# Attention output gain moved ahead of the transpose: a broadcast gain row loaded by DMA into the shared `side` scratch, with single-instruction high and low evacuations of the transposed tiles

A Trainium2 kernel in raw Bass, reviewed for correctness before it was run.

## The reference

~~~python
import jax, jax.numpy as jnp
from jax import lax
import numpy as np
D_MODEL = 1024
BATCH = 1
SEQ = 256
DEPTH = 2
N_META = 16
D_ATTN = D_MODEL // 2
D_RNN = D_MODEL - D_ATTN
N_HEADS = 8
QK_NOPE = 64
QK_ROPE = 32
QK_HEAD = QK_NOPE + QK_ROPE
V_HEAD = D_ATTN // N_HEADS
Q_LORA = 384
KV_LORA = 256
ROPE_BASE = 10000.0
N_RNN_BLOCKS = 8
RNN_BLOCK = D_RNN // N_RNN_BLOCKS
CONV_W = 4
LRU_C = 8.0
D_FF = 2816
N_EXPERTS = 8
TOP_K = 2
D_FF_EXPERT = 1408
Q_BLOCK = 128
EPS = 1e-6
N_DENSE = (DEPTH + 1) // 2
N_MOE = DEPTH // 2
SPLITS = (Q_LORA, Q_LORA + KV_LORA, Q_LORA + KV_LORA + QK_ROPE, Q_LORA + KV_LORA + QK_ROPE + D_RNN)
D_IN = Q_LORA + KV_LORA + QK_ROPE + 2 * D_RNN
kernel_name = "hymba_mla_rglru_moe_trunk"
def rmsnorm(x, g):
    xf = x.astype(jnp.float32)
    y = xf * lax.rsqrt(jnp.mean(xf * xf, axis=-1, keepdims=True) + EPS)
    return (y * g.astype(jnp.float32)).astype(x.dtype)
def rope_tables(pos):
    inv_freq = ROPE_BASE ** (-jnp.arange(0, QK_ROPE, 2, dtype=jnp.float32) / QK_ROPE)
    ang = pos.astype(jnp.float32)[..., None] * inv_freq
    return jnp.cos(ang), jnp.sin(ang)
def apply_rope(x, cos, sin):
    xf = x.astype(jnp.float32)
    x1, x2 = xf[..., : QK_ROPE // 2], xf[..., QK_ROPE // 2:]
    c, s = cos[:, :, None, :], sin[:, :, None, :]
    return jnp.concatenate([x1 * c - x2 * s, x2 * c + x1 * s], axis=-1).astype(x.dtype)
def causal_block_attention(q, k, v):
    T = q.shape[1]
    bounds = sorted(set([0, N_META] + list(range(N_META + Q_BLOCK, T, Q_BLOCK)) + [T]))
    scale = QK_HEAD ** -0.5
    outs = []
    for s, e in zip(bounds[:-1], bounds[1:]):
        sc = jnp.einsum('bqhd,bkhd->bhqk', q[:, s:e], k[:, :e]).astype(jnp.float32) * scale
        mask = jnp.arange(e)[None, :] <= jnp.arange(s, e)[:, None]
        p = jax.nn.softmax(jnp.where(mask, sc, -1e30), axis=-1)
        outs.append(jnp.einsum('bhqk,bkhd->bqhd', p.astype(v.dtype), v[:, :e]))
    return jnp.concatenate(outs, axis=1)
def mla_mixer(cq, ckv, kr, cos, sin, q_norm_g, w_uq, kv_norm_g, w_ukv, q_head_g, k_head_g):
    B, T, _ = cq.shape
    q = (rmsnorm(cq, q_norm_g) @ w_uq).reshape(B, T, N_HEADS, QK_HEAD)
    kv = (rmsnorm(ckv, kv_norm_g) @ w_ukv).reshape(B, T, N_HEADS, QK_NOPE + V_HEAD)
    k_nope, v = kv[..., :QK_NOPE], kv[..., QK_NOPE:]
    k = jnp.concatenate([k_nope, jnp.broadcast_to(kr[:, :, None, :], (B, T, N_HEADS, QK_ROPE))], axis=-1)
    q = rmsnorm(q, q_head_g)
    k = rmsnorm(k, k_head_g)
    q = jnp.concatenate([q[..., :QK_NOPE], apply_rope(q[..., QK_NOPE:], cos, sin)], axis=-1)
    k = jnp.concatenate([k[..., :QK_NOPE], apply_rope(k[..., QK_NOPE:], cos, sin)], axis=-1)
    o = causal_block_attention(q, k, v)
    return o.reshape(B, T, D_ATTN)
def _lin_combine(left, right):
    a_l, b_l = left
    a_r, b_r = right
    return a_l * a_r, a_r * b_l + b_r
def rglru_mixer(xr, gate, conv_w, conv_b, w_a, b_a, w_i, b_i, lam):
    B, T, _ = xr.shape
    xp = jnp.pad(xr, ((0, 0), (CONV_W - 1, 0), (0, 0)))
    xc = conv_b + xp[:, 0:T] * conv_w[0]
    for j in range(1, CONV_W):
        xc = xc + xp[:, j:j + T] * conv_w[j]
    xb = xc.reshape(B, T, N_RNN_BLOCKS, RNN_BLOCK)
    r = jax.nn.sigmoid(jnp.einsum('btnc,ncd->btnd', xb, w_a).reshape(B, T, D_RNN) + b_a)
    i = jax.nn.sigmoid(jnp.einsum('btnc,ncd->btnd', xb, w_i).reshape(B, T, D_RNN) + b_i)
    log_a = -LRU_C * r.astype(jnp.float32) * jax.nn.softplus(-lam.astype(jnp.float32))
    a = jnp.exp(log_a)
    mult = jnp.sqrt(-jnp.expm1(2.0 * log_a))
    b = mult * i.astype(jnp.float32) * xc.astype(jnp.float32)
    _, h = lax.associative_scan(_lin_combine, (a, b), axis=1)
    return h.astype(xr.dtype) * jax.nn.gelu(gate, approximate=True)
def swiglu(x, w_g, w_u, w_d):
    return (jax.nn.silu(x @ w_g) * (x @ w_u)) @ w_d
def moe_swiglu(x, w_router, w_g, w_u, w_d):
    B, T, D = x.shape
    xt = x.reshape(-1, D)
    logits = (xt @ w_router).astype(jnp.float32)
    top_val, top_idx = lax.top_k(logits, TOP_K)
    top_w = jax.nn.softmax(top_val, axis=-1)
    gates = jnp.sum(jax.nn.one_hot(top_idx, N_EXPERTS, dtype=jnp.float32) * top_w[..., None], axis=1)
    gates = gates.astype(x.dtype)
    out = jnp.zeros_like(xt)
    for e in range(N_EXPERTS):
        h = jax.nn.silu(xt @ w_g[e]) * (xt @ w_u[e])
        out = out + (gates[:, e:e + 1] * h) @ w_d[e]
    return out.reshape(B, T, D)
def setup_inputs(seed: int = 0) -> dict:
    key = jax.random.key(seed)
    ks = iter(jax.random.split(key, 40))
    def nrm(shape, fan_in):
        return jax.random.normal(next(ks), shape, jnp.float32) * (fan_in ** -0.5)
    def gain(shape):
        return 1.0 + 0.02 * jax.random.normal(next(ks), shape, jnp.float32)
    def bias(shape):
        return 0.02 * jax.random.normal(next(ks), shape, jnp.float32)
    x = jax.random.normal(next(ks), (BATCH, SEQ, D_MODEL), jnp.float32)
    start = jax.random.randint(next(ks), (BATCH, 1), 0, 1024, dtype=jnp.int32)
    positions = (start + jnp.arange(SEQ, dtype=jnp.int32)[None, :]).astype(jnp.int32)
    meta_tokens = jax.random.normal(next(ks), (N_META, D_MODEL), jnp.float32)
    u = jax.random.uniform(next(ks), (DEPTH, D_RNN), jnp.float32, 0.9, 0.999)
    s = u ** (1.0 / LRU_C)
    lru_lambda = jnp.log(s) - jnp.log1p(-s)
    return {
        "x": x,
        "positions": positions,
        "meta_tokens": meta_tokens,
        "norm_mix_g": gain((DEPTH, D_MODEL)),
        "w_in": nrm((DEPTH, D_MODEL, D_IN), D_MODEL),
        "q_norm_g": gain((DEPTH, Q_LORA)),
        "w_uq": nrm((DEPTH, Q_LORA, N_HEADS * QK_HEAD), Q_LORA),
        "kv_norm_g": gain((DEPTH, KV_LORA)),
        "w_ukv": nrm((DEPTH, KV_LORA, N_HEADS * (QK_NOPE + V_HEAD)), KV_LORA),
        "q_head_g": gain((DEPTH, QK_HEAD)),
        "k_head_g": gain((DEPTH, QK_HEAD)),
        "conv_w": nrm((DEPTH, CONV_W, D_RNN), CONV_W),
        "conv_b": bias((DEPTH, D_RNN)),
        "w_a": nrm((DEPTH, N_RNN_BLOCKS, RNN_BLOCK, RNN_BLOCK), RNN_BLOCK),
        "b_a": bias((DEPTH, D_RNN)),
        "w_i": nrm((DEPTH, N_RNN_BLOCKS, RNN_BLOCK, RNN_BLOCK), RNN_BLOCK),
        "b_i": bias((DEPTH, D_RNN)),
        "lru_lambda": lru_lambda,
        "attn_out_g": gain((DEPTH, D_ATTN)),
        "rnn_out_g": gain((DEPTH, D_RNN)),
        "w_out": nrm((DEPTH, D_MODEL, D_MODEL), D_MODEL),
        "norm_ffn_g": gain((DEPTH, D_MODEL)),
        "ffn_w_gate": nrm((N_DENSE, D_MODEL, D_FF), D_MODEL),
        "ffn_w_up": nrm((N_DENSE, D_MODEL, D_FF), D_MODEL),
        "ffn_w_down": nrm((N_DENSE, D_FF, D_MODEL), D_FF),
        "router_w": nrm((N_MOE, D_MODEL, N_EXPERTS), D_MODEL),
        "moe_w_gate": nrm((N_MOE, N_EXPERTS, D_MODEL, D_FF_EXPERT), D_MODEL),
        "moe_w_up": nrm((N_MOE, N_EXPERTS, D_MODEL, D_FF_EXPERT), D_MODEL),
        "moe_w_down": nrm((N_MOE, N_EXPERTS, D_FF_EXPERT, D_MODEL), D_FF_EXPERT),
    }
def reference(x, positions, meta_tokens, norm_mix_g, w_in, q_norm_g, w_uq, kv_norm_g, w_ukv,
              q_head_g, k_head_g, conv_w, conv_b, w_a, b_a, w_i, b_i, lru_lambda,
              attn_out_g, rnn_out_g, w_out, norm_ffn_g, ffn_w_gate, ffn_w_up, ffn_w_down,
              router_w, moe_w_gate, moe_w_up, moe_w_down):
    B = x.shape[0]
    meta = jnp.broadcast_to(meta_tokens[None].astype(x.dtype), (B, N_META, D_MODEL))
    h = jnp.concatenate([meta, x], axis=1)
    meta_pos = jnp.broadcast_to(jnp.arange(N_META, dtype=jnp.int32)[None, :], (B, N_META))
    pos_full = jnp.concatenate([meta_pos, positions.astype(jnp.int32) + N_META], axis=1)
    cos, sin = rope_tables(pos_full)
    for l in range(DEPTH):
        u = rmsnorm(h, norm_mix_g[l])
        proj = u @ w_in[l]
        cq, ckv, kr, xr, gt = jnp.split(proj, SPLITS, axis=-1)
        att = mla_mixer(cq, ckv, kr, cos, sin, q_norm_g[l], w_uq[l], kv_norm_g[l], w_ukv[l],
                        q_head_g[l], k_head_g[l])
        rnn = rglru_mixer(xr, gt, conv_w[l], conv_b[l], w_a[l], b_a[l], w_i[l], b_i[l], lru_lambda[l])
        mix = jnp.concatenate([rmsnorm(att, attn_out_g[l]), rmsnorm(rnn, rnn_out_g[l])], axis=-1)
        h = h + mix @ w_out[l]
        u = rmsnorm(h, norm_ffn_g[l])
        if l % 2 == 0:
            j = l // 2
            h = h + swiglu(u, ffn_w_gate[j], ffn_w_up[j], ffn_w_down[j])
        else:
            j = l // 2
            h = h + moe_swiglu(u, router_w[j], moe_w_gate[j], moe_w_up[j], moe_w_down[j])
    return h[:, N_META:]
_drawn_inputs = setup_inputs
def setup_inputs(seed=0):
    import zlib
    import numpy as np
    out = dict(_drawn_inputs(seed))
    spreads = {}
    factors = {'q_norm_g': 4.028,
     'q_head_g': 3.503,
     'k_head_g': 3.426,
     'b_a': 8.0,
     'b_i': 6.374,
     'norm_ffn_g': 2.725}
    for name, (base, spread) in spreads.items():
        noise = np.random.default_rng([zlib.crc32(name.encode()), seed]).standard_normal(out[name].shape)
        drawn = base * np.exp(spread * noise) if base else spread * noise
        out[name] = __import__('jax').numpy.asarray(drawn.astype(out[name].dtype))
    for name, factor in factors.items():
        out[name] = (out[name] * factor).astype(out[name].dtype)
    return out
~~~

## The kernel before

This version passed the check below.

Parts that the change does not touch are left out, as marked.

~~~python
import concourse.bass as bass
from concourse import mybir
from concourse.alu_op_type import AluOpType as ALU
from contextlib import ExitStack, contextmanager
import numpy as np
F32 = mybir.dt.float32
F32R = mybir.dt.float32r
I32 = mybir.dt.int32
U32 = mybir.dt.uint32
ACT = mybir.ActivationFunctionType
AX = mybir.AxisListType
P = 128
D = 1024
KD = D // P
SEQ, NMETA = 256, 16
T = SEQ + NMETA
DEPTH = 2
DH2 = D // 2
CH = DH2 // P
NH, NOPE, ROPE = 8, 64, 32
QKH = NOPE + ROPE
VH = DH2 // NH
QL, KVL = 384, 256
QC, KVC = QL // P, KVL // P
D_IN = QL + KVL + ROPE + 2 * DH2
CONV = 4
FF = 2816
FC = FF // P
NE, FE = 8, 1408
FEC = FE // P
EPS = 1e-6
TILES = [(0, NMETA), (NMETA, P), (NMETA + P, P)]
RAW = 4
SLOT = 3072
SPL = 4
PIECE = 1536
GC = 256
HALF_A = 6 * P
HALF_B = FE - HALF_A
C_ID, C_LT = 0, P
C_MASK = 2 * P
C_IOTA = C_MASK + T
C_E8 = C_IOTA + 2 * P
C_ROT = C_E8 + NE
C_FREQ = C_ROT + P
C_PAIR = C_FREQ + 1
C_QR = C_PAIR + 6
C_KR = C_QR + 8
C_LATQ, C_LATK = C_KR + 4, C_KR + 5
C_OWN = C_LATK + 1
C_TOK = C_OWN + ROPE
C_LAST = C_TOK + 2
C_ALL = C_LAST + 2
def constants():
# ... lines 55 to 66 left out
    c[:, C_FREQ] = np.tile(freq, 2 * P // ROPE)
# ... lines 68 to 76 left out
ROWS = {}
# ... lines 78 to 83 left out
NROWS = _n
def columns(inputs):
    c = np.zeros((P, P), np.float32)
    for name, (first, per) in ROWS.items():
        a = inputs["q_head_g" if name == "q_rope_g" else name]
        if name == "q_rope_g":
            c[:, first:first + DEPTH] = np.tile(a[:, NOPE:QKH], (1, P // ROPE)).T
# ... lines 91 to 94 left out
    return c
def tokens_last(inputs):
    rows = np.concatenate([inputs["meta_tokens"].reshape(NMETA, D), inputs["x"].reshape(SEQ, D)])
    return np.ascontiguousarray(rows.T.reshape(KD, P, T).transpose(1, 0, 2))
def tiles(l):
    return (0, 1, 2) if l < DEPTH - 1 else (1, 2)
def first_token(l):
# ... lines 102 to 126 left out
class Chain:
    def __init__(self, eng, sem):
        self.eng, self.sem, self.base, self.n = eng, sem, 0, 0
    def link(self, ins):
        ins.then_inc(self.sem, 1)
        self.n += 1
        self.eng.wait_ge(self.sem, self.base + self.n)
# ... lines 134 to 141 left out
PER_MIX = 12
PARTS = 4
MIX_SPLIT = 23
XR0 = QL + KVL + ROPE
W_IN_COLS = [(0, QL), (QL, KVL + ROPE), (XR0, GC), (XR0 + GC, GC), (XR0 + DH2, GC), (XR0 + DH2 + GC, GC)]
CHUNK_OF_IN = [0, 1, 2, 3, 6, 7]
UQ, UKV, WO = 4, 5, 8
W_IN_PIECES = [(0, m * P, P) for m in range(QC)] + [(1, 0, P), (1, P, P), (1, KVL + ROPE - QKH, QKH)]
W_IN_PIECES += [(j, m * P, P) for j in range(2, 6) for m in range(2)]
IN_BLOCKS = [("q", c) for c in range(QC)] + [("kv", 0), ("kv", 1), ("kr", 0)]
IN_BLOCKS += [("xr", c) for c in range(CH)] + [("gt", c) for c in range(CH)]
NB = len(IN_BLOCKS)
N_IN = NB - QC + PARTS
ATTENTION = [[("gt", 1), ("scores", 0), ("scores", 1), ("scores", 2), ("gt", 2), ("gt", 3), ("meta", 0),
              ("values", 0), ("values", 1), ("values", 2)],
             [("gt", 1), ("scores", 1), ("scores", 2), ("gt", 2), ("gt", 3), ("values", 1), ("values", 2)]]
OUT_BANK = (7, 4, 5)
VAR_AT = 8
AHEAD = 2
WARM = 5
P_BANK = (6, 7, 2)
GT_BANK = (6, 5, 4, 7)
N_FF = 2 * (FF // GC) + KD
# ... lines 165 to 250 left out
PER_EXPERT = 12
EP = 2 * PER_EXPERT
W0 = SPL
PAIRS = NE // 2
XB, XH = (3, 2), (2, 2)
TURN_A, TURN_B = ((1, 4, 1), (0, 2, 2)), ((1, 4, 2), (0, 1, 3))
META = NH
# ... lines 258 to 269 left out
ROWS_DONE = {}
# ... lines 271 to 273 left out
MIXHI = [0, CH * (len(tiles(0)) + 1)]
def build(nc, ins, out):
    pl = plan_blocks()
    B = pl.blocks
    positions = ins["positions"]
    with ExitStack() as ctx:
        def sem(name):
            return ctx.enter_context(nc.semaphore(name))
        def sb(name, shape, dt=F32, to=ctx):
            return to.enter_context(nc.sbuf_tensor(name, shape, dt))
        ps = ctx.enter_context(nc.psum_tensor("ps", [P, 8, 512], F32))
# ... lines 285 to 291 left out
        other = ExitStack()
        side = sb("side", [P, 4, DH2], to=other)
        other.close()
        uhi = sb("uhi", [P, KD, T], F32R)
        ulo = sb("ulo", [P, KD, T], F32R)
        one = sb("one", [P, 1])
        mhalf = sb("mhalf", [P, 1])
        rnv = sb("rnv", [P, 3])
        rnr = sb("rnr", [P, 3])
        rnd = sb("rnd", [P, 3])
        cosT = sb("cosT", [P, T])
        sinT = sb("sinT", [P, T])
        rt = sb("rt", [P, 3, NH])
        rv = sb("rv", [P, 5])
        gdiag = sb("gdiag", [P, 2, CH, P])
        hba = sb("hba", [P, DEPTH * CH])
        hbi = sb("hbi", [P, DEPTH * CH])
        gqk = sb("gqk", [P, DEPTH])
        sp4 = sb("sp4", [P, DEPTH * CH])
        spt = sb("spt", [P, 4, DEPTH * CH])
        small = sb("small", [P, 3, 5, NH])
        eps = sb("eps", [P, 1])
        rr = sb("rr", [P, T])
        rsb = sb("rsb", [P, T])
        nsp4 = sb("nsp4", [P, DEPTH * CH])
        scr = sb("scr", [P, 32])
        rw = sb("rw", [P, KD, NE])
        mixer = ExitStack()
        xr = sb("xr", [P, CH, T + CONV - 1], to=mixer)
        gt = sb("gt", [P, CH, T], to=mixer)
        xc = sb("xc", [P, CH, T], to=mixer)
        ta = sb("ta", [P, CH, T], to=mixer)
        tb = sb("tb", [P, CH, T], to=mixer)
        kr = sb("kr", [P, 3, T], to=mixer)
        qT = sb("qT", [P, NH, T], to=mixer)
        kT = sb("kT", [P, NH, T], to=mixer)
        vt = sb("vt", [P, 3, DH2], to=mixer)
        other = ExitStack()
        ksq = sb("ksq", [P, NH, T], to=other)
        other.close()
        mx = sb("mx", [P, 2, CH, T], F32R, to=mixer)
        latent = ExitStack()
        cq = sb("cq", [P, QC, T], to=latent)
        ckv = sb("ckv", [P, KVC, T], to=latent)
        latent.close()
        pT = sb("pT", [P, 3, 2 * P], to=mixer)
        osb = sb("osb", [P, 2, DH2], to=mixer)
        pm = kr[:, :, :].rearrange("p a t -> p (a t)")[:, DH2:DH2 + 2 * P].rearrange("p (a n) -> p a n", a=2)
        ckvm = osb[:, 1, P:P + KVC * P].rearrange("p (k n) -> p k n", k=KVC)
        mixer.close()
        other = ExitStack()
        rnh = sb("rnh", [P, CH, T + CONV - 1], F32R, to=other)
        rnl = sb("rnl", [P, CH, T], F32R, to=other)
        other.close()
        dense = ExitStack()
# ... lines 347 to 372 left out
        gsel = sb("gsel", [P, 2, 2, 8], F32R, to=moe)
        slotg = sb("slotg", [P, 2, 3], to=moe)
        sloti = sb("sloti", [P, 2], I32, to=moe)
        slot2 = sb("slot2", [P, 2], I32, to=moe)
        xeh = sb("xeh", [P, KD, 2, P], F32R, to=moe)
        xel = sb("xel", [P, KD, 2, P], F32R, to=moe)
        sg = sb("sg", [P, HALF_A], to=moe)
        act1 = sb("act1", [P, HALF_A], to=moe)
        hact = sb("hact", [P, FE], to=moe)
        heh = sb("heh", [P, FEC, P], F32R, to=moe)
        hel = sb("hel", [P, FEC, P], F32R, to=moe)
        ysb = sb("ysb", [P, 2, D], to=moe)
        moe.close()
        landed = [sem(f"landed{n}") for n in range(RAW)]
        hi_done = sem("hi_done")
        lo_done = sem("lo_done")
        w_used = sem("w_used")
        filled = sem("filled")
        emptied = [sem(f"emptied{b}") for b in range(8)]
        x_in = [sem(f"x{n}_in") for n in range(PARTS)]
        first_in = [sem(f"first{n}_in") for n in range(PARTS - 1)]
        part_used = sem("part_used")
        con_in = sem("con_in")
        vec_in = sem("vec_in")
        pos_in = sem("pos_in")
        rw_in = sem("rw_in")
        gdiag_in = sem("gdiag_in")
        out_done = sem("out_done")
        zeroed = sem("zeroed")
        ready0 = sem("ready0")
        vec_done = sem("vec_done")
        hba_done = sem("hba_done")
        h_done = sem("h_done")
        nsq_done = sem("nsq_done")
        uhi_done = sem("uhi_done")
        ulo_done = sem("ulo_done")
        u_done = sem("u_done")
        squares = sem("squares")
        rows_root = sem("rows_root")
        rows_done = sem("rows_done")
        var_done = sem("var_done")
        rstd_done = sem("rstd_done")
        rsb_done = sem("rsb_done")
        cq_raw = sem("cq_raw")
        lat_done = sem("lat_done")
        krg_done = sem("krg_done")
        krsq_done = sem("krsq_done")
        xc_done = sem("xc_done")
        ti_done = sem("ti_done")
        th_done = sem("th_done")
        s_done = sem("s_done")
        decay_done = sem("decay_done")
        root_done = sem("root_done")
        v0_done = sem("v0_done")
        spread_done = sem("spread_done")
# ... lines 428 to 486 left out
        ident = con[:, C_ID:C_ID + P]
        def col(name, l, k=0, rows=slice(0, P)):
            first, per = ROWS[name]
            n = first + l * per + k
# ... lines 491 to 498 left out
        FFB = B["ff0", 0].order
# ... lines 500 to 543 left out
        scores = [u32, u32[:, :, NMETA:], ksq]
        def osb_of(t):
            return osb[0:TILES[t][1], t % 2, :] if t else side[0:TILES[t][1], 0, :]
        def mix_in(kk, rows):
# ... lines 548 to 562 left out
        def _(sp):
# ... lines 564 to 568 left out
            def mixer_loads(l):
                pieces = {0: 4, 1: 7, 2: 9, 3: 11, 6: 13, 7: 15, 8: 17, 9: 19, 10: 21, 11: 23}
                for j in range(PER_MIX):
# ... lines 572 to 588 left out
                    if not l and not j:
                        for m in range(PARTS):
                            v = slice(2 * m, 2 * m + 2)
                            if m:
                                sp.dma_start(hT[:, v, :], ins["tokens"][:, v, :]).then_inc(x_in[m], 16)
                            sp.dma_start(slot_of(n, k, c)[:, v, :], src[:, v, :])                              .then_inc(landed[n % RAW] if m == PARTS - 1 else first_in[m], 16)
                    else:
                        sp.dma_start(slot_of(n, k, c), src).then_inc(landed[n % RAW], 16)
                    if not l and j == 1:
                        sp.dma_start(con[:, :], ins["constants"]).then_inc(con_in, 16)
                        sp.dma_start(posi[:, :], positions.to_broadcast([P, SEQ])).then_inc(pos_in, 16)
                    if j == 3:
                        if l:
# ... lines 602 to 604 left out
                        for kind, name in enumerate(("w_a", "w_i")):
                            for s in range(2):
                                r = slice(64 * s, 64 * s + 64)
                                sp.dma_start(gdiag[r, kind, :, r],
                                             ins[name][l].rearrange("(c s) a b -> s a c b", s=2)[s]).then_inc(gdiag_in, 16)
            gsrc = [ins[n][0].rearrange("(k p) c -> p k c", p=P) for n in ("ffn_w_gate", "ffn_w_up")]
            dsrc = ins["ffn_w_down"][0].rearrange("(k p) c -> p k c", p=P)
            mixer_loads(0)
            sp.dma_start(rw[:, :, :], ins["router_w"][0].rearrange("(k p) e -> p k e", p=P)).then_inc(rw_in, 16)
            for j in range(2):
                n = FF0 + j
# ... lines 616 to 657 left out
        def _(pool):
# ... lines 659 to 718 left out
            for l in range(DEPTH):
# ... lines 720 to 754 left out
                pool.wait_ge(rn_power, 2 * l + 1)
                pool.tensor_tensor(rnd[:, :], rnv[:, :], rnr[:, :], ALU.mult).then_inc(rn_power, 1)
                average_power(2)
                if l:
# ... lines 759 to 798 left out
        def _(act):
            chain = Chain(act, a_link)
            marks = [0]
            def mark(func=ACT.Copy):
                marks[0] += 1
                return act.activation(scr[:, marks[0] - 1:marks[0]], one[:, :], func)
            def settle():
                chain.link(mark())
            act.dma_start(hT[:, 0:2, :], ins["tokens"][:, 0:2, :]).then_inc(x_in[0], 16)
            act.dma_start(vec[:, :], ins["columns"]).then_inc(vec_in, 16)
            act.wait_ge(ready0, 1)
            mark()
            def split(s, land, src, i=0, chunks=0):
# ... lines 812 to 817 left out
                elif s >= SPL:
# ... lines 819 to 821 left out
                    else:
                        act.wait_ge(filled, piece_used(s - SPL) + 2 * chunks * i)
                act.activation(placed(whi, s, src), src, ACT.Copy).then_inc(hi_done, 1)
            def mix(l, *js):
                for j in js:
                    split(SPLIT0[l] + j, *mix_piece(l, j))
            def ff(c, i=0, chunks=0):
                split(FFS0 + c, *ff_piece(c), i, chunks)
            def take(b, dst, func=ACT.Copy, rows=slice(0, P), cols=slice(0, T), done=None, i=0, **kw):
                act.wait_ge(filled, b.ready(i))
                act.activation(dst, bank(b, rows, cols), func, **kw).then_inc(emptied[b.bank], 1)
            def chunk(phase, c, c0, split_it=True):
                act.wait_ge(h_done, KD * phase + c + 1)
                l, g = divmod(phase, 2)
                if split_it:
                    act.activation(uhi[:, c, c0:T], hT[:, c, c0:T], ACT.Copy,
                                   scale=col(("norm_mix_g", "norm_ffn_g")[g], l, c)).then_inc(uhi_done, 1)
                dst = u32 if split_it else qT
                act.activation(dst[:, c, c0:T], hT[:, c, c0:T], ACT.Square).then_inc(nsq_done, 1)
            def root_all(b, dst, n, done):
                act.wait_ge(filled, b.ready())
                act.activation(dst, bank(b), ACT.Sqrt, bias=eps[:, :], scale=1.0 / n).then_inc(emptied[b.bank], 1)
                act.wait_ge(emptied[b.bank], b.before + 1)
                mark().then_inc(done, 1)
# ... lines 846 to 851 left out
            def first_high(c):
                act.wait_ge(x_in[c // 2], 16)
                act.activation(uhi[:, c, :], hT[:, c, :], ACT.Copy, scale=col("norm_mix_g", 0, c)).then_inc(uhi_done, 1)
            def first_squares(cs):
                for c in cs:
                    act.activation(u32[:, c, :], hT[:, c, :], ACT.Square).then_inc(nsq_done, 1)
            def tables():
                act.wait_ge(angle, 1)
# ... lines 860 to 862 left out
                act.wait_ge(splus, 1)
                act.activation(spt[:, 1, :], spt[:, 0, :], ACT.Exp, scale=-1.0).then_inc(splus_e, 1)
            def w(e, p, *js):
                for j in js:
                    land, piece = expert_piece(in_turn(e, j))
                    split(MOES0 + j + EP * NE * p, land + PER_EXPERT * NE * p, piece, e, PER_EXPERT)
            def tokens_high(hf):
                for t in range(2):
                    b = B["ut", t, hf]
                    act.wait_ge(filled, b.ready())
                    v = slice(t * D + hf * 512, t * D + hf * 512 + 512)
                    act.activation(uhi[:, :, :].rearrange("p k t -> p (k t)")[:, v], ps[:, b.bank, :], ACT.Copy)                       .then_inc(tok_hi, 1)
            act.wait_ge(vec_in, 16)
            for m in range(PARTS):
# ... lines 877 to 881 left out
            for l in range(DEPTH):
# ... lines 883 to 890 left out
                for k, (name, c) in enumerate(IN_BLOCKS[:NB - CH]):
                    if (name, c) == ("xr", 2):
                        root_rows(B[l, "latss"], 2 * ROPE)
                    if name == "xr" and c == 0:
                        act.wait_ge(cq_raw, 6 * l + 6)
                        act.activation(u32[:, 0:QC, :], cq[:, :, :], ACT.Square).then_inc(squares, 1)
                        act.activation(u32[:, QC:QC + KVC, :], ckv[:, :, :], ACT.Square).then_inc(squares, 1)
                        act.activation(kr[NOPE:QKH, 2, :], kr[NOPE:QKH, 0, :], ACT.Square).then_inc(krsq_done, 1)
                    mix(l, *later(k))
                    if (name, c) == ("xr", 1):
# ... lines 901 to 903 left out
                def query_ropes():
                    for j in range(2):
                        b = B[l, "qro", j]
                        act.wait_ge(filled, b.ready())
                        act.activation(ksq[:, 4 + j, :], bank(b), ACT.Copy, scale=col("q_rope_g", l))
                        act.activation(u32[:, 4 + j, :], bank(b), ACT.Square).then_inc(emptied[b.bank], 1)
                def pairs(name, dst, sq, js):
                    for j in js:
                        b = B[l, name, j]
                        act.wait_ge(filled, b.ready())
                        for i in range(2):
                            act.activation(dst[0:NOPE, 2 * j + i, :], bank(b, slice(NOPE * i, NOPE * (i + 1))), ACT.Copy)
                        act.activation(sq[:, j, :], bank(b), ACT.Square).then_inc(emptied[b.bank], 1)
                query_ropes()
                pairs("qn", qT, u32, range(2))
# ... lines 919 to 948 left out
                act.wait_ge(s_done, l + 1)
                act.activation(ta[:, :, :], ta[:, :, :], ACT.Sqrt, scale=0.25).then_inc(root_done, 1)
                root_rows(B[l, "qkss"], P)
                for t in range(3):
# ... lines 953 to 959 left out
                q.then_inc(emptied[b.bank], 1)
                mark().then_inc(qscale_done, 1)
                mark(ACT.Exp)
                def gate_square(c):
                    act.wait_ge(gt_done, CH * l + c + 1)
                    act.activation(ta[:, c, :], gt[:, c, :], ACT.Square).then_inc(gsq_done, 1)
                def gate_tanh(c):
                    act.wait_ge(ginner, CH * l + c + 1)
                    act.activation(ta[:, c, :], ta[:, c, :], ACT.Tanh, scale=0.7978845608028654).then_inc(gtanh, 1)
                def rnn_square(c):
                    act.wait_ge(rnn_done, CH * l + c + 1)
                    act.activation(ta[:, c, :], xc[:, c, :], ACT.Square).then_inc(squares, 1)
                def exponential(t, h):
                    lead, n = TILES[t]
                    keys = lead + n
                    act.activation(scores[t][0:n, h, 0:keys], scores[t][0:n, h, 0:keys], ACT.Exp,
                                   bias=small[0:n, t, 1, h:h + 1], accum_out=small[0:n, t, 2, h:h + 1]).then_inc(exp_done, 1)
                def turned(t, h):
                    b = B[l, "p", t, h]
                    act.wait_ge(filled, b.ready())
                    if h >= 3:
                        act.wait_ge(pv_done, SUMS0[l, t] + h - 2)
                    act.activation(pT[:, h % 3, 0:t * P], ps[:, b.bank, 0:t * P], ACT.Copy).then_inc(emptied[b.bank], 1)
                def out_high(t):
                    lead, n = TILES[t]
                    b = B[l, "ot", t]
                    act.wait_ge(filled, b.ready())
                    for c in range(CH):
                        act.activation(mx[:, 0, c, lead:lead + n], ps[:, b.bank, c * P:c * P + n], ACT.Copy,
                                       scale=col("attn_out_g", l, c)).then_inc(mixhi, 1)
                def rn_high(c):
                    act.wait_ge(rnn_done, CH * l + c + 1)
                    act.activation(rnh[:, c, c0:T], xc[:, c, c0:T], ACT.Copy, scale=col("rnn_out_g", l, c)).then_inc(mixhi, 1)
                def exponentials(t, after=None):
                    act.wait_ge(sc_done, len(tiles(0)) * l + tiles(l).index(t) + 1)
                    for h in range(NH):
                        exponential(t, h)
                        if after is not None:
                            after(h)
                tl = tiles(l)
                def between(h):
                    if h == 3:
                        gate_tanh(0)
                    if h == 5:
                        gate_square(1)
                def out_squares(t):
                    n = TILES[t][1]
                    b = B[l, "o", t]
                    act.wait_ge(emptied[b.bank], b.before + 1)
                    act.activation(side[0:n, t + 1, :], osb_of(t), ACT.Square,
                                   accum_out=small[0:n, t, 4, 1:2]).then_inc(osq_done, 1)
                mix(l, N_IN)
                act.wait_ge(b_done, l + 1)
                gate_square(0)
                if l == 0:
                    exponentials(0)
                exponentials(1)
                exponentials(2, between)
                gate_tanh(1)
                mix(l, N_IN + 1)
                gate_square(2)
                gate_square(3)
                turned(1, 1)
                gate_tanh(2)
                turned(1, 3)
                gate_tanh(3)
                turned(1, 5)
                rn_high(0)
                turned(1, 7)
                rn_high(1)
                mix(l, N_IN + 2)
                turned(2, 1)
                rnn_square(0)
                rnn_square(1)
                turned(2, 3)
                rn_high(2)
                rnn_square(2)
                turned(2, 5)
                rn_high(3)
                rnn_square(3)
                turned(2, 7)
                if l == 0:
                    out_squares(0)
                out_squares(1)
                mix(l, N_IN + 3)
                out_squares(2)
# ... lines 1046 to 1059 left out
                if l == 0:
                    ff(KD - 1 - SPL)
                    mark(ACT.Sqrt)
                    act.wait_ge(n2_filled, 1)
                    act.activation(rsb[:, :], ps[:, 4, 0:T], ACT.Copy).then_inc(n2_part, 1)
                    act.wait_ge(n2_filled, 2)
                    act.activation(rsb[:, :], ps[:, 4, 0:T], ACT.Sqrt, bias=eps[:, :], scale=1.0 / (ROPE * D)).then_inc(n2_root, 1)
                    def tanh_gate(k):
                        act.wait_ge(gs_done, k)
                        act.activation(tff[:, :, :], gsf[:, :, :], ACT.Tanh, scale=0.5).then_inc(sgff, 1)
                    with act.Fori(0, 5) as i:
                        for g in range(2):
# ... lines 1072 to 1077 left out
                            act.wait_ge(aff_done, 2 * i + g + 1)
                            act.activation(ahi[:, bass.ds(4 * i + 2 * g, 2), :], aff[:, :, :], ACT.Copy).then_inc(ahi_done, 1)
                    ff(44)
                    ff(45)
# ... lines 1082 to 1084 left out
                    act.wait_ge(aff_done, 11)
                    act.activation(ahi[:, 20:22, :], aff[:, :, :], ACT.Copy).then_inc(ahi_done, 1)
                    for m in range(KD):
                        if m < KD - 2:
# ... lines 1089 to 1095 left out
            def experts(p):
                e0 = NE * p
                base = [XB[b] * NE * p for b in range(2)]
                def tokens(low, i):
                    for b in range(4):
                        act.wait_ge(xg_full, 8 * PAIRS * p + 4 * low + b + 1 + 8 * i)
                        act.activation((xel if low else xeh)[:, 2 * b:2 * b + 2, :, :],
                                       ps[:, b, :].rearrange("p (k h n) -> p k h n", k=2, h=2), ACT.Copy).then_inc(xg_free, 1)
                def result(e, side, early=False):
                    act.wait_ge(w_used, W0 + EP * (e + e0 + 1))
                    act.wait_ge(slot_done, e + e0 + 1)
                    if p or not early:
                        act.wait_ge(scattered, 16 * (e + e0 - 1))
                    act.activation(ysb[:, side, :], ps[:, 4:6, :].rearrange("p b n -> p (b n)"), ACT.Copy,
                                   scale=slotg[:, side, 0:1]).then_inc(y_done, 1)
                def expert(e, half, gathers, more, first=False):
                    n0 = [base[bk] + XB[bk] * e for bk in range(2)]
                    used = W0 + EP * (e + e0)
                    def sigmoid(hf, width):
                        act.wait_ge(w_used, used + 8 * hf + 4)
                        act.wait_ge(slot_done, e + e0 + 1)
                        act.activation(sg[:, 0:2 * width].rearrange("p (b n) -> p b n", b=2), ps[:, 0:2, 0:width],
                                       ACT.Tanh, scale=slotg[:, half, 1:2]).then_inc(sg_done, 1)
                    def turned(k0, bks):
                        for bk, cnt, blk in bks:
                            act.wait_ge(xr_full[bk], n0[bk] + blk)
                            act.activation(heh[:, k0:k0 + cnt, :], ps[:, 6 + bk, 0:cnt * P].rearrange("p (k n) -> p k n", k=cnt),
                                           ACT.Copy).then_inc(xr_hi[bk], 1)
                            k0 += cnt
                    if not first:
# ... lines 1126 to 1159 left out
                for hf in range(2):
# ... lines 1161 to 1164 left out
                    v = slice(hf * 512, hf * 512 + 512)
                    act.activation(ysb[:, 1, v], ps[:, 4 + hf, :], ACT.Copy, scale=slotg[:, 1, 0:1])                       .then_inc(y_done if hf else half_done, 1)
            experts(0)
            act.wait_ge(flag_done, 1)
# ... lines 1169 to 1175 left out
        def _(dve):
# ... lines 1177 to 1190 left out
            def lo(s, land, src, i=0, chunks=0):
                dve.wait_ge(hi_done, s + 1 + 2 * chunks * i)
                dve.tensor_tensor(placed(wlo, s, src), src, placed(whi, s, src).bitcast(F32), ALU.subtract).then_inc(lo_done, 1)
            def mix(l, *js):
                for j in js:
# ... lines 1196 to 1205 left out
            def low_chunk(phase, c, c0):
                l, g = divmod(phase, 2)
                dve.wait_ge(uhi_done, KD * phase + c + 1)
                dve.scalar_tensor_tensor(ulo[:, c, c0:T], hT[:, c, c0:T], col(("norm_mix_g", "norm_ffn_g")[g], l, c),
                                         uhi[:, c, c0:T].bitcast(F32), ALU.mult, ALU.subtract).then_inc(ulo_done, 1)
            dve.wait_ge(vec_in, 16)
            for m in range(PARTS):
# ... lines 1213 to 1219 left out
            for l in range(DEPTH):
# ... lines 1221 to 1263 left out
                r = slice(NOPE, QKH)
                dve.tensor_scalar(kr[r, 1, :], kr[r, 0, :], col("k_head_g", l, 0, r), None, ALU.mult).then_inc(krg_done, 1)
                def gelu_gate(c):
                    scaled("gt", c)
# ... lines 1268 to 1330 left out
                                                     accum_out=small[0:n, t, 0, h:h + 1])
                        q.then_inc(emptied[b.bank], 1)
                        if t == 2 and h == 3:
                            scan(0)
                    dve.wait_ge(emptied[b.bank], b.before + 1)
                    dve.tensor_scalar(small[0:n, t, 1, :], small[0:n, t, 0, :], -1.0, None, ALU.mult).then_inc(sc_done, 1)
                def turned(t, h):
                    b = B[l, "p", t, h]
                    cols = t * P if h < META else TILES[t][1]
                    dve.wait_ge(filled, b.ready())
                    if t and h >= 3:
                        dve.wait_ge(pv_done, SUMS0[l, t] + h - 2)
                    dve.tensor_copy(pT[:, h % 3, 0:cols], ps[:, b.bank, 0:cols]).then_inc(emptied[b.bank], 1)
                def averages(t):
                    n = TILES[t][1]
                    o = osb_of(t)
                    dve.wait_ge(exp_done, NH * (len(tiles(0)) * l + tiles(l).index(t) + 1))
                    link(dve.reciprocal(small[0:n, t, 3, :], small[0:n, t, 2, :]))
                    b = B[l, "o", t]
                    dve.wait_ge(filled, b.ready())
                    dve.tensor_tensor(o.rearrange("p (h d) -> p h d", h=NH), ps[0:n, b.bank, :].rearrange("p (h d) -> p h d", h=NH),
                                      small[0:n, t, 3, :].rearrange("p (h o) -> p h o", o=1).to_broadcast([n, NH, VH]), ALU.mult)\
                       .then_inc(emptied[b.bank], 1)
                def normed(t):
                    n = TILES[t][1]
                    dve.wait_ge(rstd_done, POWERS[l, ("att", t)])
                    dve.wait_ge(rn_power, 2 * (l + 1))
                    dve.tensor_scalar(osb_of(t), osb_of(t), rv[0:n, t:t + 1], rnd[0:n, t:t + 1], ALU.mult, ALU.mult)\
                       .then_inc(on_done, 1)
                high = {}
                at = MIXHI[l]
                for what in ["rn", *tiles(l)]:
                    at += CH
                    high[what] = at
                def out_low(t):
                    lead, n = TILES[t]
                    b = B[l, "ot", t]
                    dve.wait_ge(filled, b.ready())
                    dve.wait_ge(mixhi, high[t])
                    for c in range(CH):
                        q = dve.scalar_tensor_tensor(mx[:, 1, c, lead:lead + n], ps[:, b.bank, c * P:c * P + n],
                                                     col("attn_out_g", l, c), mx[:, 0, c, lead:lead + n].bitcast(F32),
                                                     ALU.mult, ALU.subtract)
                    q.then_inc(emptied[b.bank], 1)
                def rn_low(*cs):
                    for c in cs:
                        dve.wait_ge(mixhi, high["rn"] - CH + c + 1)
                        q = dve.scalar_tensor_tensor(rnl[:, c, c0:T], xc[:, c, c0:T], col("rnn_out_g", l, c),
                                                     rnh[:, c, c0:T].bitcast(F32), ALU.mult, ALU.subtract)
                    if CH - 1 in cs:
                        q.then_inc(rnlo, 1)
                def group_sums():
                    b = B[l, "rnpart"]
                    dve.wait_ge(filled, b.ready())
                    dve.tensor_copy(tb[:, 0, c0:T], bank(b, cols=slice(c0, T))).then_inc(emptied[b.bank], 1)
                def rn_variance():
                    b = B[l, "rnvar"]
                    dve.wait_ge(filled, b.ready())
                    if l == 0:
                        dve.tensor_scalar(rnv[0:NMETA, 0:1], ps[0:NMETA, b.bank, 0:1], 1.0 / (ROPE * DH2), EPS, ALU.mult, ALU.add)
                    dve.tensor_scalar(rnv[:, 1:3], ps[:, b.bank, 1:3], 1.0 / (ROPE * DH2), EPS, ALU.mult, ALU.add)\
                       .then_inc(emptied[b.bank], 1)
                def gelu_inner(c):
                    dve.wait_ge(gsq_done, CH * l + c + 1)
                    link(dve.tensor_scalar(ta[:, c, :], ta[:, c, :], 0.044715, 1.0, ALU.mult, ALU.add))
                    dve.tensor_tensor(ta[:, c, :], ta[:, c, :], gt[:, c, :], ALU.mult).then_inc(ginner, 1)
                def gelu_times(c):
                    dve.wait_ge(gtanh, CH * l + c + 1)
                    link(dve.scalar_tensor_tensor(ta[:, c, :], ta[:, c, :], 1.0, gt[:, c, :], ALU.add, ALU.mult))
                    dve.scalar_tensor_tensor(xc[:, c, :], ta[:, c, :], 0.5, xc[:, c, :], ALU.mult, ALU.mult).then_inc(rnn_done, 1)
                for t in tiles(l):
# ... lines 1402 to 1446 left out
                if l:
                    g0 = ROWS["norm_ffn_g"][0] + l * KD
                    dve.wait_ge(rw_in, 16)
                    dve.tensor_tensor(rw[:, :, :], rw[:, :, :], vec[:, g0:g0 + KD].rearrange("p (k o) -> p k o", o=1)
                                      .to_broadcast([P, KD, NE]), ALU.mult).then_inc(rwg_done, 1)
                def tokens_low(t, hf):
                    b = B["ut", t, hf]
                    dve.wait_ge(tok_hi, 2 * hf + t + 1)
                    v = slice(t * D + hf * 512, t * D + hf * 512 + 512)
                    dve.tensor_tensor(ulo[:, :, :].rearrange("p k t -> p (k t)")[:, v], ps[:, b.bank, :],
                                      uhi[:, :, :].rearrange("p k t -> p (k t)")[:, v].bitcast(F32), ALU.subtract)                       .then_inc(emptied[b.bank], 1)
                    if t:
                        dve.engine_nop().then_inc(tok_lo, 1)
# ... lines 1460 to 1483 left out
                if l == 0:
# ... lines 1485 to 1487 left out
                    def group(banks, k, gate_at, m, lows):
# ... lines 1489 to 1504 left out
                        dve.tensor_tensor(alo[:, bass.ds(m, 2), :], aff[:, :, :], ahi[:, bass.ds(m, 2), :].bitcast(F32),
                                          ALU.subtract).then_inc(alo_done, 1)
                    dve.wait_ge(rsb_done, 2)
                    dve.engine_nop().then_inc(alo_done, 1)
# ... lines 1509 to 1569 left out
            dve.wait_ge(filled, b.ready())
            dve.tensor_scalar(rv[:, 3:5], ps[:, b.bank, 0:2], 1.0 / D, EPS, ALU.mult, ALU.add).then_inc(var_done, 1)
            dve.engine_nop().then_inc(emptied[b.bank], 1)
            tokens_low(1, 1)
# ... lines 1574 to 1579 left out
            dve.wait_ge(rstd_done, POWERS[1, "n2"])
            dve.tensor_tensor(rtmp[:, 0, 0:2], rtmp[:, 0, 0:2], rv[:, 3:5], ALU.mult).then_inc(top_done, 1)
            w(0, 0, 2)
            def shares():
# ... lines 1584 to 2210 left out
                    gather(tokh, (b,))
                gather_low(0)
                expert(0, 0, 0, None, True)
                expert(1, 1, 0, 1)
                with pe.Fori(0, PAIRS - 2) as i:
                    expert(2 * i + 2, 0, i + 1, None)
                    expert(2 * i + 3, 1, i + 1, i + 2)
                expert(NE - 2, 0, PAIRS - 1, None)
                expert(NE - 1, 1, PAIRS - 1, None)
            experts(0)
            pe.wait_ge(flag_done, 1)
            more = pe.value_load(flag[0:1, 0:1], min_val=0, max_val=1)
            with pe.If(more > 0):
                experts(1)
            with pe.Else():
                pe.nop()
            pe.nop()
_INS = ["positions", "w_in", "w_uq", "w_ukv", "w_a", "w_i", "w_out", "ffn_w_gate", "ffn_w_up", "ffn_w_down", "router_w",
        "moe_w_gate", "moe_w_up", "moe_w_down"]
def kernel(**inputs):
    import concourse.bacc as _bacc
    from concourse.bass_utils import run_bass_kernel_spmd as _run
    nc = _bacc.Bacc("TRN2", target_bir_lowering=False, num_devices=1)
    arrays, aps = {}, {}
    given = {name: np.ascontiguousarray(inputs[name]) for name in _INS}
    given["constants"] = constants()
    given["columns"] = columns(inputs)
    given["tokens"] = tokens_last(inputs)
    for name, a in given.items():
        arrays[f"in_{name}_dram"] = a
        aps[name] = nc.dram_tensor(f"in_{name}_dram", a.shape, mybir.dt.from_np(a.dtype), kind="ExternalInput").ap()
    out = nc.dram_tensor("out_0_dram", (1, SEQ, D), F32, kind="ExternalOutput").ap()
    build(nc, aps, out)
    r = _run(nc, [arrays], core_ids=[0])
    return r.results[0]["out_0_dram"]
~~~

## The change

The per-channel gain `attn_out_g` is now applied while tokens are still on partitions, as a row multiplied in `normed`, instead of as a per-partition column after the transpose. ScalarE fetches the row once per layer by broadcast DMA into `side[:, 3, :]`, and the third row of squares moves to a shared scratch row to make room. With the gain gone from the evacuation, `out_high` and `out_low` each become one instruction over all four 128-column groups instead of four. Values and semaphore totals stay the same, and ScalarE and VectorE issue fewer short instructions.

~~~diff
--- before.py
+++ after.py
@@ -315,8 +315,9 @@
         rsb = sb("rsb", [P, T])
         nsp4 = sb("nsp4", [P, DEPTH * CH])
         scr = sb("scr", [P, 32])
         rw = sb("rw", [P, KD, NE])
+        rr3 = sb("rr3", [P, 3])
         mixer = ExitStack()
         xr = sb("xr", [P, CH, T + CONV - 1], to=mixer)
         gt = sb("gt", [P, CH, T], to=mixer)
         xc = sb("xc", [P, CH, T], to=mixer)
@@ -396,8 +397,9 @@
         vec_in = sem("vec_in")
         pos_in = sem("pos_in")
         rw_in = sem("rw_in")
         gdiag_in = sem("gdiag_in")
+        grow_in = sem("grow_in")
         out_done = sem("out_done")
         zeroed = sem("zeroed")
         ready0 = sem("ready0")
         vec_done = sem("vec_done")
@@ -983,11 +985,10 @@
                 def out_high(t):
                     lead, n = TILES[t]
                     b = B[l, "ot", t]
                     act.wait_ge(filled, b.ready())
-                    for c in range(CH):
-                        act.activation(mx[:, 0, c, lead:lead + n], ps[:, b.bank, c * P:c * P + n], ACT.Copy,
-                                       scale=col("attn_out_g", l, c)).then_inc(mixhi, 1)
+                    turns = ps[:, b.bank, :].rearrange("p (c n) -> p c n", n=P)[:, :, 0:n]
+                    act.activation(mx[:, 0, :, lead:lead + n], turns, ACT.Copy).then_inc(mixhi, CH)
                 def rn_high(c):
                     act.wait_ge(rnn_done, CH * l + c + 1)
                     act.activation(rnh[:, c, c0:T], xc[:, c, c0:T], ACT.Copy, scale=col("rnn_out_g", l, c)).then_inc(mixhi, 1)
                 def exponentials(t, after=None):
@@ -1005,17 +1006,20 @@
                 def out_squares(t):
                     n = TILES[t][1]
                     b = B[l, "o", t]
                     act.wait_ge(emptied[b.bank], b.before + 1)
-                    act.activation(side[0:n, t + 1, :], osb_of(t), ACT.Square,
+                    act.activation(side[0:n, 1 + t % 2, :], osb_of(t), ACT.Square,
                                    accum_out=small[0:n, t, 4, 1:2]).then_inc(osq_done, 1)
                 mix(l, N_IN)
                 act.wait_ge(b_done, l + 1)
                 gate_square(0)
                 if l == 0:
                     exponentials(0)
                 exponentials(1)
                 exponentials(2, between)
+                b = B[l, "gt", CH - 1]
+                act.wait_ge(filled, b.ready())
+                act.dma_start(side[:, 3, :], ins["gains"][l:l + 1].to_broadcast([P, DH2])).then_inc(grow_in, 16)
                 gate_tanh(1)
                 mix(l, N_IN + 1)
                 gate_square(2)
                 gate_square(3)
@@ -1354,9 +1358,12 @@
                 def normed(t):
                     n = TILES[t][1]
                     dve.wait_ge(rstd_done, POWERS[l, ("att", t)])
                     dve.wait_ge(rn_power, 2 * (l + 1))
-                    dve.tensor_scalar(osb_of(t), osb_of(t), rv[0:n, t:t + 1], rnd[0:n, t:t + 1], ALU.mult, ALU.mult)\
+                    if t == tiles(l)[0]:
+                        dve.wait_ge(grow_in, 16 * (l + 1))
+                    link(dve.tensor_tensor(rr3[0:n, t:t + 1], rv[0:n, t:t + 1], rnd[0:n, t:t + 1], ALU.mult))
+                    dve.scalar_tensor_tensor(osb_of(t), osb_of(t), rr3[0:n, t:t + 1], side[0:n, 3, :], ALU.mult, ALU.mult)\
                        .then_inc(on_done, 1)
                 high = {}
                 at = MIXHI[l]
                 for what in ["rn", *tiles(l)]:
@@ -1366,13 +1373,11 @@
                     lead, n = TILES[t]
                     b = B[l, "ot", t]
                     dve.wait_ge(filled, b.ready())
                     dve.wait_ge(mixhi, high[t])
-                    for c in range(CH):
-                        q = dve.scalar_tensor_tensor(mx[:, 1, c, lead:lead + n], ps[:, b.bank, c * P:c * P + n],
-                                                     col("attn_out_g", l, c), mx[:, 0, c, lead:lead + n].bitcast(F32),
-                                                     ALU.mult, ALU.subtract)
-                    q.then_inc(emptied[b.bank], 1)
+                    turns = ps[:, b.bank, :].rearrange("p (c n) -> p c n", n=P)[:, :, 0:n]
+                    dve.tensor_tensor(mx[:, 1, :, lead:lead + n], turns, mx[:, 0, :, lead:lead + n].bitcast(F32), ALU.subtract)\
+                       .then_inc(emptied[b.bank], 1)
                 def rn_low(*cs):
                     for c in cs:
                         dve.wait_ge(mixhi, high["rn"] - CH + c + 1)
                         q = dve.scalar_tensor_tensor(rnl[:, c, c0:T], xc[:, c, c0:T], col("rnn_out_g", l, c),
@@ -2234,8 +2239,9 @@
     arrays, aps = {}, {}
     given = {name: np.ascontiguousarray(inputs[name]) for name in _INS}
     given["constants"] = constants()
     given["columns"] = columns(inputs)
+    given["gains"] = np.ascontiguousarray(inputs["attn_out_g"].reshape(DEPTH, DH2))
     given["tokens"] = tokens_last(inputs)
     for name, a in given.items():
         arrays[f"in_{name}_dram"] = a
         aps[name] = nc.dram_tensor(f"in_{name}_dram", a.shape, mybir.dt.from_np(a.dtype), kind="ExternalInput").ap()
~~~

## The check

The check is the build for the chip, then a run in the instruction-level simulator with its race detector on. The run must end, and the outputs must be finite and agree with the reference within bounds. The ways it can end:

A. it passes
B. a data race: two accesses to the same memory (SBUF, PSUM or DRAM) that nothing orders, a PSUM bank conflict among them
C. a semaphore race: a wait that different increments can meet, or an increment or clear that is not ordered with a wait and can change what the wait sees
D. deadlock or hang: instructions wait on each other for ever, whether the build finds the cycle, the simulator stops, or the run times out
E. NaN or inf turns up in an output or on the way
F. wrong values: finite, but they differ from the reference by more than the check allows
G. a read of memory that was never written or still holds another tile's data, or an access out of bounds
H. the build refuses the kernel: no space, an operand or instruction that the hardware rules do not allow, or a check of the builder such as low-precision accumulation
I. the chip stops the program with an error

## The review, before the run

**Gain row against `uhi`.** `side` was released before `uhi` was allocated, so it lies under it. Row 3 covers words 1536 to 2047 of `uhi`'s 2176 per partition, which fall in chunks 5 to 7. The last readers of `uhi` in the mixer are the `gt` projections. ScalarE waits `act.wait_ge(filled, b.ready())` for `B[l, "gt", CH - 1]` before the DMA, and both `ATTENTION` lists place `("gt", 3)` after every other `gt` block. VectorE's reads in `low_chunk` precede those matmuls through `ulo_done`. The write is safe.

**Gain row until `uhi` is rewritten.** `normed` reads row 3, then signals `on_done`. The transpose, `mx`, output projection and `h_done` follow, and only then does `chunk` (in layer 0) or `tokens_high` (in layer 1) rewrite `uhi`. The path is closed.

**`grow_in`.** There is one DMA of 16 per layer, and the waits are 16 and 32. Layer 1's DMA comes long after layer 0's wait. The wait sits only under `if t == tiles(l)[0]`, so it relies on `normed` being called in tile order. The call sites are not shown, but `high` is built in that order.

**New ScalarE wait.** Could waiting for gt 3 before `gate_tanh(1)` close a cycle? Weight pieces 11 to 14 feed gt 0 to 3, and `mix(l, N_IN)` is piece 15, so all gt pieces have been split by then. `exponentials(2)` already waited for `sc_done`, so the scores are out of their banks. The later `gate_square(3)` needed gt 3 anyway. No cycle found.

**`mixhi`.** Four increments of 1 become one of `CH` = 4. Layer 0 still totals 4 + 3·4 = 16, which equals `MIXHI[1]`, and `high[t]` still steps by 4. A compute increment above 1 has no other example in the code shown, so the builder could object.

**PSUM bank of `ot`.** `out_low` still waits for `mixhi` before reading the bank that ScalarE read. It increments `emptied` once, as before. The view `[P, 4, n]` selects the same columns `c*P : c*P+n`, including n = 16.

**`rr3`.** It is written under `link(...)`, so the following scalar-pointer read on the same engine is ordered. It has one column per tile, and the slice `0:n` matches. It adds 12 bytes per partition before padding. SBUF is heavily overlaid and looks nearly full, so a small space risk remains.

**Numerics.** `(osb * rr3) * gain` has column index h·64+d, which equals c·128+p after the transpose, as `col("attn_out_g", l, c)` did. `out_squares` still reads the ungained row, because `normed` waits for `rstd_done`. High plus low still reconstructs the transposed value.

**Squares scratch, the least trusted place.** `side[0:n, 1 + t % 2, :]` gives rows 1, 2, 1 for t = 0, 1, 2. In layer 0, `out_squares(0)` writes partitions 0 to 15 of row 1 and `out_squares(2)` writes all 128. Nobody reads the row, so no value can go wrong; only a write-after-write on ScalarE is in question.

`out_squares(2)` waits on `emptied` from VectorE's `averages(2)`. That proves `turned(2, 7)` finished, which is just before `out_squares(0)`. It does not by itself prove that `out_squares(0)` finished, unless VectorE had waited on something later from ScalarE first. Such a wait could be on `hi_done` for piece `N_IN + 3`, and that order is not shown.

The code gives each `mark()` its own `scr` column, which hints that same-engine rewrites are avoided on purpose. Against that, one engine finishes in order: the code relies on a trailing `engine_nop` or a last `q.then_inc` covering earlier instructions. Two other ScalarE instructions and a wait also stand between the two writes. This is a real suspicion, but not the likeliest outcome.

Chances: A 0.54, B 0.29, C 0.02, D 0.04, E 0.01, F 0.03, G 0.01, H 0.05, I 0.01.

Forecast: A.

## The result

The version failed with a data race.

~~~text
RaceCondition: Single-core race (core 0)
WRITE(side) without proper synchronization with prior op WRITE(side) which is Activation instruction #158, but this WRITE is only synchronized with Activation instructions through #157.
Prior Instruction I-979 : ACT Activation wait:S[emptied5]>=5 out=[dt.float32@side_set+512:[[2048, 16], [1, 512]], dt.float32@small_set+33:[[120, 16], [1, 1]]] in=[dt.float32@side_set:[[2048, 16], [1, 512]], 0, 1, 0] func=ActivationFunctionType.Square  update:S[osq_done]++1
Current Instruction I-986 : ACT Activation wait:S[emptied5]>=6 out=[dt.float32@side_set+512:[[2048, 128], [1, 512]], dt.float32@small_set+113:[[120, 128], [1, 1]]] in=[dt.float32@osb_set:[[1024, 128], [1, 512]], 0, 1, 0] func=ActivationFunctionType.Square  update:S[osq_done]++1
~~~

## The repair

A later version passed the same check. Against the failing version:

~~~diff
--- before.py
+++ after.py
@@ -1001,19 +1001,20 @@
                 def between(h):
                     if h == 3:
                         gate_tanh(0)
                     if h == 5:
                         gate_square(1)
                 def out_squares(t):
                     n = TILES[t][1]
                     b = B[l, "o", t]
                     act.wait_ge(emptied[b.bank], b.before + 1)
-                    act.activation(side[0:n, 1 + t % 2, :], osb_of(t), ACT.Square,
+                    to = side[0:n, t, :] if t else tb[0:n, 1:3, :].rearrange("p a n -> p (a n)")[:, 0:DH2]
+                    act.activation(to, osb_of(t), ACT.Square,
                                    accum_out=small[0:n, t, 4, 1:2]).then_inc(osq_done, 1)
                 mix(l, N_IN)
                 act.wait_ge(b_done, l + 1)
                 gate_square(0)
                 if l == 0:
                     exponentials(0)
                 exponentials(1)
                 exponentials(2, between)
                 b = B[l, "gt", CH - 1]
~~~

## Why

**The fault.** The change gave row 3 of `side` to the gain, and the squares of three tiles were put into two rows: `act.activation(side[0:n, 1 + t % 2, :], osb_of(t), ACT.Square,`. Before, the row was `t + 1`, so tiles 0, 1 and 2 had rows 1, 2 and 3. Now they have rows 1, 2 and 1. `out_squares(0)` and `out_squares(2)` both write words 512 to 1023 of `side`, and they overlap on partitions 0 to 15.

**Reading the message.** Both outputs start at `side_set+512`, which is row 1.
- The prior write covers 16 partitions and reads `side_set`, which is `osb_of(0)`. Its accumulator is at `small_set+33`, and 0·40 + 4·8 + 1 = 33.
- The current write covers 128 partitions and reads `osb_set`, row 0, which is `osb_of(2)`. Its accumulator is at 113 = 2·40 + 33.

So the pair is `out_squares(0)` and `out_squares(2)`. It lies in layer 0, because tile 0 is squared only under `if l == 0:`. In layer 1 the tiles are 1 and 2, with rows 2 and 1, and this overlap does not arise.

**Why nothing orders them.** ScalarE's code order is `turned(2, 7)`, `out_squares(0)`, `out_squares(1)`, `mix(l, N_IN + 3)`, `out_squares(2)`. The last waits for `emptied5` to reach 6, which VectorE's `averages(2)` increments. That instruction waits on `filled` for the attention output of tile 2, which depends on the probabilities copied by `turned(2, 7)`.

The wait therefore proves ScalarE finished through `turned(2, 7)`, the activation just before `out_squares(0)`. The message says the same: synchronized through #157, while the prior write is #158. Reading #157 as `turned(2, 7)` follows from code order; the tool does not name it.

`out_squares(0)` announces its completion on `osq_done`. The printed ScalarE code has no wait on `osq_done` before `out_squares(2)`. By the message, no other wait carries that completion back either. The checker does not take issue order on ScalarE as order between two writes.

**The repair.** The one expression that matters is `to = side[0:n, t, :] if t else tb[0:n, 1:3, :].rearrange("p a n -> p (a n)")[:, 0:DH2]`, passed as the activation's output.
- Tiles 1 and 2 get rows 1 and 2 of `side`.
- Tile 0 goes to `tb`, where rows 1 and 2 hold 2·272 = 544 contiguous words, enough for 512.
- Row 3 stays with the gain, and row 0 stays with tile 0's attention output.

The two writes no longer share a byte. This is a cure by separation, not a silencing of the check. The printed diff changes nothing else. The gain DMA, `grow_in`, `rr3`, the merged evacuations and the `mixhi` increment of `CH` stand unchanged in the version that passed, so none of them causes a failure of this check.

**Not settled.** What orders the borrowed part of `tb` against its other users is mostly in lines left out; the passing run is the evidence for it. Keeping the shared row and making ScalarE wait for `out_squares(0)` would also order the pair (not run).

## On a chip

In the printed code only the checker objects: nothing reads the elementwise squares, and the useful result goes to `small[0:n, t, 4, 1:2]`, a separate word for each tile, so either landing order leaves the same sums. This rests on the printed code; no chip run is shown, and a reader of that row in the lines left out would change the answer.

## The review in hindsight

The review found the exact pair, named it as the place of least trust, and worked out that the wait proves only `turned(2, 7)`. It then discounted the race: "Against that, one engine finishes in order: the code relies on a trailing `engine_nop` or a last `q.then_inc` covering earlier instructions."

That argument covers a different case. A late increment vouches for earlier instructions only to an instruction that waits, itself or through other semaphores, place after that increment. Here the intervening ScalarE instructions increment too, but nothing shown carries those counts back to ScalarE before `out_squares(2)`. "Two other ScalarE instructions and a wait also stand between the two writes" counts distance, not an ordering edge.

The printed code shows the convention. `Chain.link` makes an engine wait on its own semaphore, `root_all` waits on the `emptied` that its own activation has just raised, and the change itself wraps the `rr3` write in `link(...)`. The old index `t + 1` kept even dead scratch rows apart. Set beside the review's own finding, these pointed to B. Whether VectorE waited on a later `hi_done` first was in lines left out, and the review flagged that fairly.

## What to carry to other kernels

When a change folds several scratch rows into fewer, list every pair of writes that now share bytes and name the wait or explicit drain that carries the first one's completion to the second, even on one engine such as ScalarE and even if nobody reads the data. The race detector counts a write to dead scratch like any other. A wait proves an engine's progress only as far as the last instruction whose completion reached the waiter through semaphores; instructions issued in between add nothing. If no such wait or drain exists, moving one write to a separate buffer removes that overlap, as the repair here did without a new wait; the moved write must then be checked in the same way against that buffer's other users.
